# A change to a kernel

A Trainium2 kernel in raw Bass. Each change is traced through the code before it is run; then its result is given, and at the end why.

## The inputs

From the reference program:

~~~python
D_MODEL = 1024
BATCH = 1
SEQ = 1024
DEPTH = 1
D_CONV = 512
CONV_K = 3
N_HEADS = 8
HEAD_DIM = 64
D_ATTN = N_HEADS * HEAD_DIM
N_IDX_HEADS = 8
IDX_DIM = 64
TOPK_MAX = 256
Q_BLOCK = 128
N_BUCKETS = 32
MAX_EXACT = 16
MAX_DISTANCE = 128
D_FF = -(-8 * D_MODEL // (3 * 256)) * 256
EPS = 1e-6
PROJ_SIZES = (
    D_CONV, D_CONV, D_CONV,
    D_ATTN, HEAD_DIM, HEAD_DIM,
    N_IDX_HEADS * IDX_DIM, IDX_DIM,
    N_IDX_HEADS,
    D_MODEL, D_MODEL,
)
N_PROJ = int(sum(PROJ_SIZES))
PROJ_SPLITS = [int(v) for v in np.cumsum(PROJ_SIZES)[:-1]]
DEPTH_2 = 2
N_A = DEPTH_2 // 2
N_B = DEPTH_2 - N_A
EXPAND = 2
A_WIDTH = EXPAND * D_MODEL
POOL_WINDOWS = (2, 4, 8, 16)
N_POOL_GROUPS = len(POOL_WINDOWS)
GROUP_WIDTH = A_WIDTH // N_POOL_GROUPS
N_HEADS_2 = D_MODEL // HEAD_DIM
N_KV_HEADS = max(1, N_HEADS_2 // 8)
GQA_GROUPS = N_HEADS_2 // N_KV_HEADS
B_WIDTH = N_HEADS_2 * HEAD_DIM
WINDOW = 128
BLOCK = 128
NEG_INF = -1e30
_drawn_inputs = setup_inputs
def setup_inputs(seed=0):
    out = dict(first_inputs(seed))
    for name, value in second_inputs(seed + 1).items():
        if name != "x":
            out[name + "_2"] = value
    return out
def setup_inputs(seed=0):
    import zlib
    import numpy as np
    out = dict(_drawn_inputs(seed))
    spreads = {}
    factors = {'b_gate': 8.0,
     'g_ffn': 4.18,
     'g_final': 2.687,
     'norm_g_2': 4.14,
     'ada_b_2': 3.817,
     'a_scale_2': 3.036,
     'kv_norm_g_2': 8.0,
     'kv_ada_b_2': 8.0,
     'b_sinks_2': 37.023,
     'rel_bias_2': 3.197}
    for name, (base, spread) in spreads.items():
        noise = np.random.default_rng([zlib.crc32(name.encode()), seed]).standard_normal(out[name].shape)
        drawn = base * np.exp(spread * noise) if base else spread * noise
        out[name] = __import__('jax').numpy.asarray(drawn.astype(out[name].dtype))
    for name, factor in factors.items():
        out[name] = (out[name] * factor).astype(out[name].dtype)
    return out
~~~

## The kernel

This version passes the check below. Parts that the changes do not touch are left out, as marked.

~~~python
from contextlib import ExitStack
import numpy as np
import concourse.bass as bass
from concourse import mybir
F32 = mybir.dt.float32
FR = mybir.dt.float32r
ALU = mybir.AluOpType
ACT = mybir.ActivationFunctionType
AXX = mybir.AxisListType.X
S = 1024
NT = 8
T = 4096
# ... lines 13 to 28 left out
    def up(self, *events):
        self.n += self.step
        for event in events:
            self.table[event] = (self.name, self.n)
        return self.sem
class Ins:
    def then_inc(self, sem, n):
        return self
# ... lines 37 to 39 left out
    def wait_ge(self, signal, n):
        if signal is not None and self.passed.get(signal.name, 0) < n:
            self.e.wait_ge(signal.sem, n)
            self.passed[signal.name] = n
# ... lines 44 to 47 left out
    def activation(self, *a, **k):
        return self.e.activation(*a, **k) if self.e else Ins()
    def tensor_tensor(self, *a, **k):
        return self.e.tensor_tensor(*a, **k) if self.e else Ins()
# ... lines 52 to 71 left out
    def dma_start(self, *a, **k):
        return self.e.dma_start(*a, **k) if self.e else Ins()
# ... lines 74 to 80 left out
        self.ap, self.before, self.taken = ap, [], 0
# ... lines 82 to 91 left out
class Net:
# ... lines 93 to 96 left out
        self.by = "pool"
        self.sig = {}
        self.units = self.n_blocks = 0
    def tell(self, name, sem, step=1):
        self.sig[name] = Signal(self.table, name, sem, step)
        return self.sig[name]
    def at(self, *event):
        if self.dry:
            return None, 0
        name, n = self.table[event]
        return self.sig[name], n
    def sb(self, name, tile, cols=S, dt=F32, off=0, parts=128):
        key = (name, tile, dt)
        if key not in self.mem:
            self.mem[key] = self.nc.alloc_sbuf_tensor_at(name, [parts, cols], dt, offset=BASE + tile * T + off)
        return self.mem[key]
# ... lines 113 to 118 left out
    def setup(self):
# ... lines 120 to 127 left out
            self.mem["ps"] = [self.nc.alloc_psum_tensor(f"ps{i}", [128, S], F32) for i in range(4)]
# ... lines 129 to 144 left out
        self.st = small("st", 128)
# ... lines 146 to 153 left out
        self.gb = self.sb("gbias", 51, 384, off=2048, parts=32)
# ... lines 155 to 167 left out
        smt = m("sm", 28, cols=off[-1])
        self.SM = [smt[:, off[b]:off[b + 1]] for b in range(NT)]
        self.T1 = m("t1", 34, cols=2048)
# ... lines 171 to 174 left out
        self.OT = m("ot", 8, cols=4096)
# ... lines 176 to 187 left out
        self.bh2 = [m(f"bh2{j}", i, FR) for j, i in enumerate((4, 5, 6, 7, 0, 1, 16, 17))]
        self.bl2 = [m(f"bl2{j}", i, FR) for j, i in enumerate((32, 33, 34, 35, 2, 3, 18, 19))]
# ... lines 190 to 204 left out
        self.kx0, self.kx1, self.vt = m("kx0", 28), m("kx1", 29), m("vt", 30)
        self.K2 = [(m(f"k2h{i}", 8 + 2 * i, FR), m(f"k2l{i}", 9 + 2 * i, FR)) for i in range(2)]
        self.V2 = m("v2f", 12)
        self.nsk = self.sb("nsk", 51, 16, F32, 2816)
        self.T2 = [m(f"t2{i}", 24 + 2 * i, cols=2048) for i in range(2)]
        self.PT2 = [m(f"ptw{i}", t) for i, t in enumerate((13, 14, 15, 31))]
        self.qb = [(m(f"q2h{i}", 20 + i, FR), m(f"q2l{i}", 22 + i, FR)) for i in range(2)]
# ... lines 212 to 219 stand in the diff
        self.gd = self.dram("gdist", [24, 384])
        self.cv = self.dram("cv", [512, S])
        self.gates = self.dram("gates", [2048, S])
        self.xs = self.dram("xs", [S, S])
        self.hd = self.dram("hd", [22 * 128, S])
        self.qd = self.dram("qd", [3072, S])
# ... lines 226 to 231 left out
        self.spare = [m(f"spare{i}", t) for i, t in enumerate((34, 35, 14, 15))]
        self.n2 = Norm("n2", self.XO, t[0], None, None, half(t[3])[:1], None, direct=True)
        self.quot = self.sb("quot", 51, 512)
        self.g1sq = self.sb("g1sq", 51, 256, off=2048)
# ... lines 236 to 241 left out
        self.n5 = five("n5", self.Y)
    def seven(self, name, tiles):
        def parts(i, off, dt, n):
            return self.sb(f"{name}{n}{i}", MAIN + i, 512, dt, off)[:, :]
# ... lines 246 to 271 left out
    def ps(self, key):
        return self.places[key]
# ... lines 274 to 294 left out
    def add_raw(self, name, tile, after=()):
        self.raws.append([(name, self.sb(f"raw{name}", tile)), tuple(after)])
    def add_slot(self, tile, after=()):
# ... lines 298 to 346 left out
        at = {kind: b0 + i for i, kind in enumerate(kinds)}
# ... lines 348 to 381 left out
    def act_w(self, e, key, ahead=6):
        while self.n_act < self.upto(key, ahead):
            b = self.n_act
            kind, u, c, n, pair = self.blocks[b]
            for event in self.slot_free[b]:
                e.wait_ge(*self.at(*event))
            e.wait_ge(*(self.at("raw", u) if kind == "w" else self.at("wsum", b)))
            src = self.raw_of[u][1][:, c:c + n] if kind == "w" else self.block_sum(b)
            e.activation(self.block_hi(b)[:, 0:n], src, ACT.Copy).then_inc(self.sig["whi"].up(("bhi", b)), 1)
            self.n_act += 1
    def block_sums(self, e, b, signal):
        kind, u, c, n, pair = self.blocks[b]
        u, v, at = pair
# ... lines 395 to 417 left out
    def low_w(self, e, who, key, ahead, signal):
        end, at = self.upto(key, ahead), self.made_by[who]
        while at[0] < end:
# ... lines 421 to 435 left out
            e.tensor_tensor(self.block_lo(b)[:, 0:n], src, self.block_hi(b)[:, 0:n].bitcast(F32),
                            ALU.subtract).then_inc(signal.up(("blo", b)), 1)
    def pool_w(self, e, key, ahead=6):
        self.low_w(e, "pool", key, ahead, self.sig["wlo"])
# ... lines 440 to 442 left out
        for _ in self.gemm_steps(e, *a, **k):
            pass
    def gemm_steps(self, e, key, u, acts, halves=(0, 1), col0=0, m=128, hooks={}, end=True, wide=True):
        _, nk, n = self.plan[u]
# ... lines 447 to 475 left out
        for before in half.before:
            e.wait_ge(*self.at("free", before))
        self.takes += 1
        half.before, half.taken = [key], self.takes
# ... lines 480 to 537 left out
        u, at = self.pair(key, w0, w1)
# ... lines 539 to 555 left out
    def act_p1(self, e, key, to, free):
# ... lines 557 to 559 left out
        e.activation(to, self.ps((key, "a")), ACT.Copy).then_inc(self.sig["evac"].up(("p1", key)), 1)
    def dve_uv(self, e, key, o):
# ... lines 562 to 564 left out
        e.tensor_tensor(U, U, self.ps((key, "b")), ALU.subtract).then_inc(vec.up(("U", key), ("free", (key, "b"))), 1)
# ... lines 566 to 573 left out
    def dve_c12(self, e, key, o, to, free=()):
# ... lines 575 to 682 left out
    def act_rstd(self, e, nm, h):
        c = slice(h * 512, h * 512 + 512)
        p = self.ps(("sums", nm.name, h))
        for k in range(2 if nm.two else 1):
            e.wait_ge(*self.at("prod", "rstd", nm.name, h, k))
            marks = [("r", nm.name, h, k)] + ([("free", ("sums", nm.name, h))] if k or not nm.two else [])
            e.activation((nm.R, nm.acc2)[k][:, c], p[:, k * 512:k * 512 + 512], ACT.Copy).then_inc(
# ... lines 690 to 698 left out
    def dve_steps(self, e, nm, p, h, g, lo, hi, shift=None, after=(), turned=False, tiles=None):
# ... lines 700 to 702 left out
        for j in range(NT + 1):
# ... lines 704 to 719 left out
            if k >= 0 and k % 2 == 0:
# ... lines 721 to 727 left out
                if shift is None:
                    e.tensor_tensor(lo[k][:, c], s, hi[k][:, c].bitcast(F32), ALU.subtract).then_inc(
                        self.sig["vlo"].up(*marks), 1)
                else:
                    e.scalar_tensor_tensor(out=lo[k][:, c], in0=s, scalar=shift(k), in1=hi[k][:, c].bitcast(F32),
                                           op0=ALU.add, op1=ALU.subtract).then_inc(self.sig["vlo"].up(*marks), 1)
# ... lines 734 to 738 left out
    def act_steps(self, e, nm, p, h, hi, shift=None, after=(), tiles=None):
        c = slice(h * 512, h * 512 + 512)
        for j in range(NT):
# ... lines 742 to 752 left out
            else:
                e.activation(hi[j][:, c], s, ACT.Copy).then_inc(done(("nhi", nm.name, p, h, j)), 1)
            yield j
    def pool_scaled(self, e, nm, p, h, lo, hi, hooks={}, tiles=range(NT)):
        c = slice(h * 512, h * 512 + 512)
        for j in tiles[1::2]:
            i = self.sc_place(nm, p, j)
            e.wait_ge(*self.at("nhi", nm.name, p, h, j))
            e.tensor_tensor(lo[j][:, c], nm.sc[i % len(nm.sc)], hi[j][:, c].bitcast(F32), ALU.subtract).then_inc(
# ... lines 762 to 767 left out
        for before in first if i < 4 else [("prod", "sq", nm.name, (i - 4) // 8, (i - 4) % 8)]:
# ... lines 769 to 789 left out
    def pe_sums2(self, e, nm, h):
        e.wait_ge(*self.at("rows", nm.name, h))
# ... lines 792 to 828 left out
    def dve_scale(self, e, nm, j, h, g, before=()):
# ... lines 830 to 841 left out
    def block_low(self, e, B, block, i, src, shift=None):
# ... lines 843 to 845 left out
        if shift is None:
            e.tensor_tensor(B.lo[block][i], src, hi, ALU.subtract).then_inc(done, 1)
        else:
            e.scalar_tensor_tensor(out=B.lo[block][i], in0=src, scalar=shift, in1=hi, op0=ALU.add,
                                   op1=ALU.subtract).then_inc(done, 1)
    def act_high(self, e, B, block, i, src, shift=None):
        done = self.sig["ahi"].up(("sethi", B.name, block, i))
        if shift is None:
            e.activation(B.hi[block][i], src, ACT.Copy).then_inc(done, 1)
# ... lines 855 to 868 left out
    def dve_set1(self, e, nm, B, g, after, hooks={}, shift=None):
# ... lines 870 to 875 left out
        for block in ("T1", "T3", "T2", "B22", "T4"):
# ... lines 877 to 880 left out
            for i in range(5):
                if i < 4 and block == "T1":
                    e.wait_ge(*self.at("scaled", nm.name, 1, i))
                    e.tensor_tensor(src[i], x0[i], x1[i], ALU.subtract).then_inc(vec.up(("set", B.name, "T1", i)), 1)
                if i < 4 and block == "T3":
# ... lines 886 to 888 left out
                    if shift is None:
                        e.tensor_tensor(src[i], x1[4 + i], x1[i], ALU.subtract).then_inc(done, 1)
                    else:
                        e.scalar_tensor_tensor(out=src[i], in0=x1[4 + i], scalar=self.dsh[:, i:i + 1], in1=x1[i],
                                               op0=ALU.add, op1=ALU.subtract).then_inc(done, 1)
# ... lines 894 to 901 left out
                if i and block == "T2":
                    e.wait_ge(*self.at("set", B.name, "T2", i - 1))
                    done = vec.up(("set", B.name, "T4", i - 1))
                    if shift is None:
                        e.tensor_tensor(B.f32["T4"][i - 1], src[i - 1], x0[3 + i], ALU.subtract).then_inc(done, 1)
                    else:
                        e.scalar_tensor_tensor(out=B.f32["T4"][i - 1], in0=src[i - 1], scalar=shift(3 + i),
                                               in1=x0[3 + i], op0=ALU.subtract, op1=ALU.subtract).then_inc(done, 1)
# ... lines 910 to 914 left out
    def act_set1(self, e, nm, B, after, hooks={}, shift=None):
# ... lines 916 to 926 left out
    def dve_t1(self, e, i):
# ... lines 928 to 930 left out
        e.tensor_tensor(self.B2.f32["T1"][i], x[:, 0:512], x[:, 512:1024], ALU.subtract).then_inc(
            self.sig["vec"].up(("set", "B2", "T1", i)), 1)
    def dve_t3(self, e, i):
# ... lines 934 to 936 left out
        e.tensor_tensor(x[:, 512:1024], y[:, 512:1024], x[:, 512:1024], ALU.subtract).then_inc(
# ... lines 938 to 944 left out
    def dve_t4(self, e, i):
        e.wait_ge(*self.at("set", "B2", "T2", i))
        e.tensor_tensor(self.B2.f32["T4"][i], self.B2.f32["T2"][i], self.XO[4 + i][:, 0:512], ALU.subtract).then_inc(
# ... lines 948 to 971 left out
    def sp_start(self, e):
        A, C, sig = self.A, self.C, self.sig
        e.dma_start(self.ident[:, :], C["ident"]).then_inc(sig["id"].up(("id",)), 16)
# ... lines 975 to 986 left out
    def act_rows(self, e):
        for name, r in ROWS:
# ... lines 989 to 994 left out
            if n1:
                e.dma_start(self.va[r:r + n1, 0:128], src[0:n1, :]).then_inc(self.sig["rows"].up(("rows",)), 16)
# ... lines 997 to 1008 left out
    def pe_start(self, e):
        h = self.halves
        e.wait_ge(*self.at("id"))
# ... lines 1012 to 1015 left out
        e.wait_ge(*self.at("rows"))
# ... lines 1017 to 1031 left out
    def act_turned(self, e, h, j):
        e.wait_ge(*self.at("prod", "xt", h, j))
        e.activation(self.XT[j][:, h * 512:h * 512 + 512], self.ps(("xt", h, j)), ACT.Copy).then_inc(
# ... lines 1035 to 1148 left out
    def sp_index(self, e):
# ... lines 1150 to 1159 left out
        e.dma_start(self.kt2[0:64, :], self.kt[0:64, :]).then_inc(self.sig["swap0"].up(("first", 0)), 16)
        e.dma_start(self.kt2[64:128, :], self.kt[0:64, :]).then_inc(self.sig["swap0"].up(("swap", 0)), 16)
        self.sp_w(e, ("iq", 1))
        e.wait_ge(*self.at("table"))
        e.dma_start(self.gd, self.gb[0:24, :]).then_inc(self.sig["gst"].up(("gst",)), 16)
# ... lines 1165 to 1168 left out
    def act_k_hi(self, e, i, after):
# ... lines 1170 to 1172 left out
        e.activation(self.KH[:, :], self.kt2[:, :], ACT.Copy).then_inc(self.sig["ahi"].up(("khi", i)), 1)
    def k_lo(self, e, i, signal):
        e.wait_ge(*self.at("khi", i))
        e.tensor_tensor(self.KL[:, :], self.kt2[:, :], self.KH[:, :].bitcast(F32), ALU.subtract).then_inc(
            signal.up(("klo", i)), 1)
    def act_index(self, e):
# ... lines 1179 to 1183 left out
        e.activation(self.kt[0:72, :], self.ps("ik")[0:72, :], ACT.Copy).then_inc(
            self.sig["evac"].up(("kt0",), ("free", "ik")), 1)
        for j in range(4):
# ... lines 1187 to 1190 left out
            e.activation(self.qh[j][:, :], self.ps(("iq", j))[:, :], ACT.Copy).then_inc(
# ... lines 1192 to 1210 left out
    def dve_q_lo(self, e, j):
        e.wait_ge(*self.at("iqh", j))
        e.wait_ge(*self.at("xd", 4 + j))
        e.scalar_tensor_tensor(out=self.ql[j][:, :], in0=self.ps(("iq", j))[:, :], scalar=1.0,
                               in1=self.qh[j][:, :].bitcast(F32), op0=ALU.mult, op1=ALU.subtract).then_inc(
# ... lines 1216 to 1228 left out
        ps = [self.take(e, key, W > 512) for key in keys]
# ... lines 1230 to 1364 left out
    def sp_qkv(self, e):
# ... lines 1366 to 1368 left out
        e.dma_start(self.kt2[0:64, :], self.kt[0:64, :]).then_inc(self.sig["swap1"].up(("first", 1)), 16)
        e.dma_start(self.kt2[64:128, :], self.kt[0:64, :]).then_inc(self.sig["swap1"].up(("swap", 1)), 16)
        for j in range(4):
            self.sp_w(e, ("q", j))
            if j == 1:
                e.wait_ge(*self.at("gst"))
# ... lines 1375 to 1377 left out
    def act_qkv(self, e):
# ... lines 1379 to 1382 left out
        e.activation(self.kt[:, :], self.ps("kv"), ACT.Copy).then_inc(self.sig["evac"].up(("kt1",), ("free", "kv")), 1)
# ... lines 1384 to 1397 left out
    def pool_qkv(self, e):
        self.pool_w(e, "kv")
        self.k_lo(e, 1, self.sig["plo"])
        for j in range(4):
            self.pool_w(e, ("q", j), 4 if j == 3 else 6)
            if j < 3:
                i = self.QT + j
                e.wait_ge(*self.at("qhi", j))
                e.tensor_tensor(self.ql[j][:, :], self.tmp[i % 5][:, :], self.qh[j][:, :].bitcast(F32),
                                ALU.subtract).then_inc(self.sig["plo"].up(("qlo", j), ("tfree", i)), 1)
# ... lines 1408 to 1418 left out
    def act_values(self, e, key, row, after):
# ... lines 1420 to 1422 left out
        e.activation(self.VF[:, :].rearrange("p (i c) -> p i c", c=64),
                     self.ps(key)[:, :].rearrange("p (i c) -> p i c", c=128)[:, :, row:row + 64], ACT.Copy).then_inc(
            self.sig["evac"].up(("values",), ("free", key)), 1)
    def pe_attend(self, e):
        self.pe_values_pads(e, "v1", self.kt, ("kt1",))
        def score(n, late=True):
# ... lines 1429 to 1434 left out
            for part, (s0, s1) in enumerate(self.parts1(b)):
# ... lines 1436 to 1439 left out
                ins.then_inc(self.sig["prod"].up(*(("prod", ("s", n + k, part)) for k in (0, 1))), 1)
# ... lines 1441 to 1495 left out
    def turned1(self, e, n, by, signal):
        b, hd = self.ITEMS1[n]
        for part, i0, i1 in self.turns1(b):
# ... lines 1499 to 1501 left out
            e.wait_ge(*self.at("prod", ("p", n, part)))
            to, src = self.PT[n % 8][:, i0 * 128:i1 * 128], self.ps(("p", n, part))[:, 0:(i1 - i0) * 128]
            ins = e.activation(to, src, ACT.Copy) if by == "act" else e.tensor_copy(to, src)
            ins.then_inc(signal.up(("pt", n, part), ("free", ("p", n, part))), 1)
    def last_of(self, i):
        return max(n for n in range(64) if n % 7 == (59 + i) % 5)
    def act_attend(self, e):
        def shares(n):
            b, hd = self.ITEMS1[n]
            if hd == 7:
# ... lines 1512 to 1514 left out
                e.activation(self.RS[:, :], self.ps(("r", b)), ACT.Copy).then_inc(
# ... lines 1516 to 1518 left out
        def stored(n):
            b, hd = self.ITEMS1[n]
            if n % 2:
                o = self.OT[:, hd // 2 * S + b * 128:hd // 2 * S + b * 128 + 128]
                e.wait_ge(*self.at("pv", n // 2))
                e.activation(o, self.ps(("o", n // 2))[:, 0:128], ACT.Copy).then_inc(
# ... lines 1525 to 1533 left out
        def conv(n):
# ... lines 1535 to 1537 left out
            for j in range(4):
                e.wait_ge(*self.at("chl", j))
                e.activation(self.ch[j][:, :], self.tmp[(self.CH + j) % 5][:, :], ACT.Copy).then_inc(
# ... lines 1541 to 1550 left out
        e.activation(self.qh[3][:, :], self.ps(("q", 3))[:, :], ACT.Copy).then_inc(self.sig["ahi"].up(("qhi", 3)), 1)
# ... lines 1552 to 1556 left out
    def dve_attend(self, e):
# ... lines 1558 to 1605 left out
        e.scalar_tensor_tensor(out=self.ql[3][:, :], in0=self.ps(("q", 3))[:, :], scalar=1.0,
                               in1=self.qh[3][:, :].bitcast(F32), op0=ALU.mult, op1=ALU.subtract).then_inc(
            self.sig["vlo"].up(("qlo", 3), ("free", ("q", 3))), 1)
        pipeline(64, [(0, top_far), (2, share), (0, top_near), (3, self.odd(turned)), (2, self.even(turned))])
    def pool_attend(self, e):
        t1 = self.T1[:, :].rearrange("p (h c) -> p h c", h=8)[:, :, 0:128]
        e.wait_ge(*self.at("t1", 7))
# ... lines 1613 to 1683 left out
    def act_branch(self, e):
        for event in self.ATTENDED:
            e.wait_ge(*self.at(*event))
        for j in range(4):
            e.activation(self.oh[j][:, :], self.OT[:, j * S:j * S + S], ACT.Copy).then_inc(
                self.sig["ahi"].up(("ohi", j)), 1)
        for j0 in range(0, 8, 2):
            for side in (0, 1):
                self.act_w(e, ("branch", side, j0))
                if side:
                    for j in (j0, j0 + 1):
                        e.wait_ge(*self.at("merged", j))
                        e.activation(self.mh[j][:, :], self.merged(j), ACT.Copy).then_inc(
# ... lines 1697 to 1699 left out
    def conv_lo(self, e, j, signal):
        e.wait_ge(*self.at("chi", j))
        e.tensor_tensor(self.cl[j][:, :], self.tmp[(self.CH + j) % 5][:, :], self.ch[j][:, :].bitcast(F32),
                        ALU.subtract).then_inc(signal.up(("clo", j), ("tfree", self.CH + j)), 1)
    def dve_branch(self, e):
# ... lines 1705 to 1708 left out
        for j in range(4):
            e.wait_ge(*self.at("ohi", j))
            e.tensor_tensor(self.ol[j][:, :], self.OT[:, j * S:j * S + S], self.oh[j][:, :].bitcast(F32),
                            ALU.subtract).then_inc(self.sig["vlo"].up(("olo", j)), 1)
# ... lines 1713 to 1722 left out
    def pool_branch(self, e):
# ... lines 1724 to 1727 left out
        for j0 in range(0, 8, 2):
            for side in (0, 1):
                self.pool_w(e, ("branch", side, j0))
                if side:
                    for j in (j0, j0 + 1):
                        i = self.BR + 4 * (j // 2) + j % 2
                        e.wait_ge(*self.at("mhi", j))
                        e.tensor_tensor(self.ml[j][:, :], self.merged(j), self.mh[j][:, :].bitcast(F32),
                                        ALU.subtract).then_inc(self.sig["plo"].up(("mlo", j), ("tfree", i)), 1)
# ... lines 1737 to 1759 left out
    def dve_update(self, e, nm, name, h, j, before, gate=None, squares=True):
# ... lines 1761 to 1806 left out
    def dve_out(self, e):
# ... lines 1808 to 1810 left out
        def t1():
# ... lines 1812 to 1841 left out
    def pe_down(self, e, name, g, W, rows, tiles, places, hooks={}):
# ... lines 1843 to 1864 left out
        self.by = "dve"
# ... lines 1866 to 1872 left out
        self.by = "pool"
    def ada_part(self, f):
        return (f - 4) // 2, (f - 4) % 2
    def pe_ada(self, e, f):
        if not 4 <= f <= 19:
            return
        g, part = self.ada_part(f)
# ... lines 1880 to 1884 left out
        ins.then_inc(self.sig["prod"].up(("prod", ("ada", g, part)), ("prod", ("ada", g))), 1)
    def act_ada(self, e, f):
        if not 4 <= f <= 19:
            return
        g, part = self.ada_part(f)
        e.wait_ge(*self.at("prod", ("ada", g, part)))
        for i in range(4):
            p, k = self.ps(("ada", g, part))[:, i * 128:i * 128 + 128], 8 * g + 4 * part + i
            e.activation(p, p, ACT.Copy, accum_out=self.mod[:, k:k + 1]).then_inc(
# ... lines 1894 to 1944 left out
    def act_ffn(self, e):
# ... lines 1946 to 1955 left out
        e.activation(self.quot[:, :], self.ps(("sums", "n2", 1))[:, 0:512], ACT.Copy).then_inc(
# ... lines 1957 to 2007 left out
    def act_down(self, e, f):
        e.wait_ge(*self.at("hload", f))
        e.activation(self.GP[f][0][:, :], self.GF[f][:, :], ACT.Copy).then_inc(
            self.sig["ahi"].up(("ghi", "down", f)), 1)
    def dve_ffn(self, e):
# ... lines 2013 to 2090 left out
        e.tensor_tensor(self.dsh[:, :], self.mod[:, 4:8], self.mod[:, 0:4], ALU.subtract).then_inc(vec.up(("dsh",)), 1)
# ... lines 2092 to 2105 left out
    def dve_down(self, e, f):
        e.wait_ge(*self.at("ghi", "down", f))
        e.tensor_tensor(self.GP[f][1][:, :], self.GF[f][:, :], self.GP[f][0][:, :].bitcast(F32),
                        ALU.subtract).then_inc(self.sig["vlo"].up(("glo", "down", f)), 1)
# ... lines 2110 to 2123 left out
    def dve_ada(self, e, steps):
        vec = self.sig["vec"]
        for c in steps:
            acc = self.ada_acc[c // 8 % 2]
            w, row = self.ada[c % 2], self.cact[:, c % 8:c % 8 + 1]
            e.wait_ge(*self.at("adaw", c))
            e.wait_ge(*self.at("cact"))
            if c % 8 == 0:
                if c >= 16:
                    e.wait_ge(*self.at("prod", ("ada", c // 8 - 2)))
                e.tensor_scalar(acc[:, :], w[:, :], row, None, ALU.mult).then_inc(vec.up(("adasum", c)), 1)
# ... lines 2135 to 2210 left out
        self.by = "dve"
# ... lines 2212 to 2222 left out
        self.by = "pool"
# ... lines 2224 to 2227 left out
        for part in ((0, 1, 2), (3,)) if g == 3 else ((0, 1, 2, 3),):
# ... lines 2229 to 2345 left out
    def act_u(self, e, t):
# ... lines 2347 to 2350 left out
        e.activation(self.uz(t)[1][:, 0:512], self.ps((key, "a")), ACT.Copy).then_inc(
# ... lines 2352 to 2354 left out
    def act_pooled(self, e, t):
        e.wait_ge(*self.at("pooled", t))
        e.activation(self.PO[t % 4][0][:, :], self.uz(t)[1][:, :], ACT.Copy).then_inc(
            self.sig["ahi"].up(("phi", t)), 1)
    def act_y(self, e, f):
        e.wait_ge(*self.at("prod", ("y", f)))
        done = self.sig["evac"].up(("ycopy", f), ("free", ("y", f)))
        if f < 12:
            for event in [("ystored", f - 1)] if f else map(self.free_of, self.dropped.get("x", ())):
                e.wait_ge(*self.at(*event))
            e.activation(self.tmp[4][:, :], self.ps(("y", f)), ACT.Copy).then_inc(done, 1)
        else:
            e.wait_ge(*self.at("prod", ("uz", 15), "P3"))
            e.activation(self.gy[f][:, :], self.ps(("y", f)), ACT.Copy).then_inc(done, 1)
# ... lines 2369 to 2373 left out
    def act_gated(self, e, f):
        e.wait_ge(*self.at("gated", f))
        e.activation(self.GA[f][0][:, :], self.gy[f][:, :], ACT.Copy).then_inc(self.sig["ahi"].up(("ghi", "pool", f)), 1)
# ... lines 2377 to 2454 left out
    def dve_windows(self, e, t):
# ... lines 2456 to 2473 left out
        e.scalar_tensor_tensor(out=u[:, :], in0=src[:, :], scalar=1.0 / w, in1=u[:, :], op0=ALU.mult,
                               op1=ALU.subtract).then_inc(vec.up(("pooled", t)), 1)
    def dve_pooled(self, e, t):
        H, L = self.PO[t % 4]
        e.wait_ge(*self.at("phi", t))
        e.tensor_tensor(L[:, :], self.uz(t)[1][:, :], H[:, :].bitcast(F32), ALU.subtract).then_inc(
# ... lines 2480 to 2486 left out
    def dve_gated_low(self, e, f):
        e.wait_ge(*self.at("ghi", "pool", f))
        e.tensor_tensor(self.GA[f][1][:, :], self.gy[f][:, :], self.GA[f][0][:, :].bitcast(F32), ALU.subtract).then_inc(
# ... lines 2490 to 2494 left out
    def pe_keys(self, e):
# ... lines 2496 to 2507 left out
        self.pe_halves_of_two(e, ("k2", "v2"), [self.w8(self.A["w_kv_2"], 128 * i) for i in range(2)],
# ... lines 2509 to 2515 left out
        for p, j in enumerate(self.B_ORDER):
            if p == 12:
                self.pe_values_pads(e, "v2t", self.vt, ("vt",))
# ... lines 2519 to 2538 left out
    def b_place_free(self, h):
        return lambda j: [self.POOL_OUT] if j < 6 else [("prod", "v2", 0), ("prod", "v2")][h:h + 1]
    POOLED = ("prod", ("pool", 2, 7))
    POOL_OUT = ("prod", ("pl", 1, 7), 1)
    def sp_keys(self, e):
        self.half_units(e, "pl", 256, self.sp_w)
        self.sp_w(e, "k2")
        self.sp_w(e, "v2")
# ... lines 2547 to 2554 left out
        e.dma_start(self.kx0[64:128, :], self.kx0[0:64, :]).then_inc(self.sig["kx0"].up(("kxt", 0)), 16)
        e.dma_start(self.kx1[0:64, :], self.kx1[64:128, :]).then_inc(self.sig["kx1"].up(("kxt", 1)), 16)
        for p, j in enumerate(self.B_ORDER):
            if p == 3:
                e.wait_ge(*self.at("gst"))
                e.wait_ge(*self.at("prod", "v2"))
                for kv in range(2):
                    self.sp_table(e, f"t2{kv}", self.T2[kv], 8 + 8 * kv)
            if p in (10, 12):
                for q in (p - 10, p - 9):
# ... lines 2565 to 2570 stand in the diff
            if j in self.HALVED:
                self.sp_half(e, j, 0, self.tmpr[i % 5], i)
            elif j < 8:
                for k, row, event in ((i, j, ("bcopy", j)), (i + 1, 16 + j, ("qlow", j))):
                    e.wait_ge(*self.at(*event))
                    e.dma_start(self.qd[row * 128:row * 128 + 128, :], self.tmpr[k % 5][:, :].bitcast(F32)).then_inc(
                        self.sig[f"st{k % 5}"].up(("qd", row), ("t3free", k)), 16)
            else:
                e.wait_ge(*self.at("bcopy", j))
                e.dma_start(self.qd[j * 128:j * 128 + 128, :], self.tmp[i % 5][:, :]).then_inc(
                    self.sig[f"st{i % 5}"].up(("qd", j), ("t3free", i)), 16)
    def b_tile(self, j):
        return {5: 18, 6: 19, 7: 23}.get(j, 2 * j if j < 8 else 2 + j)
    def sp_half(self, e, j, h, tile, i):
        c = slice(h * 512, h * 512 + 512)
        for part, row, event in ((0, j, ("bcopy", j, h)), (1, 16 + j, ("qlow", j, h))):
            e.wait_ge(*self.at(*event))
            e.dma_start(self.qd[row * 128:row * 128 + 128, c], tile[:, part * 512:part * 512 + 512].bitcast(F32)).then_inc(
                self.sig[f"st{i % 5}"].up(("qd", row, h), *([("t3free", i)] if part else [])), 16)
    def act_half(self, e, j, h, tile):
        e.wait_ge(*self.at("prod", ("bq", h, j), h))
        e.activation(tile[:, 0:512], self.ps(("bq", h, j))[:, 0:512], ACT.Copy, scale=0.125).then_inc(
            self.sig["ahi"].up(("bcopy", j, h)), 1)
    def dve_half(self, e, j, h, tile):
        e.wait_ge(*self.at("bcopy", j, h))
        e.scalar_tensor_tensor(out=tile[:, 512:1024], in0=self.ps(("bq", h, j))[:, 0:512], scalar=0.125,
                               in1=tile[:, 0:512].bitcast(F32), op0=ALU.mult, op1=ALU.subtract).then_inc(
            self.sig["vlo"].up(("qlow", j, h), ("free", ("bq", h, j))), 1)
    def sp_queries(self, e, s):
        j, h = s % 8, s // 8
        for part, row in enumerate((j, 16 + j)):
            e.wait_ge(*(self.at("qd", row, h) if j in self.HALVED else self.at("qd", row)))
            e.dma_start(self.q_place(s)[part].bitcast(F32), self.qd[row * 128:row * 128 + 128, h * 512:h * 512 + 512]).then_inc(
                self.sig[f"ld{4 * part + s % 4}"].up((("q2hi", "q2lo")[part], s)), 16)
# ... lines 2605 to 2607 left out
    def b_tmp_free(self, e, i):
        if i >= 5:
            e.wait_ge(*self.at("t3free", 18 if i == 23 else i - 5))
# ... lines 2611 to 2615 left out
    def act_keys(self, e):
# ... lines 2617 to 2646 left out
        self.act_w(e, "v2", 4)
# ... lines 2648 to 2651 left out
        e.wait_ge(*self.at("prod", "v2"))
        e.activation(self.kx0[0:64, :], self.ps("k2")[0:64, :], ACT.Copy).then_inc(self.sig["evac"].up(("kx", 0)), 1)
        e.activation(self.kx1[64:128, :], self.ps("k2")[64:128, :], ACT.Copy).then_inc(
            self.sig["evac"].up(("kx", 1), ("free", "k2")), 1)
        e.activation(self.vt[:, :], self.ps("v2"), ACT.Copy).then_inc(self.sig["evac"].up(("vt",), ("free", "v2")), 1)
        self.act_scaled(e, n4, 3, 1, self.bh2, self.md(24), tiles=self.b_place_free(1))
        self.act_w(e, ("b", 1), 4)
        for p, j in enumerate(self.B_ORDER):
# ... lines 2660 to 2664 left out
            if p == 12:
                e.wait_ge(*self.at("prod", "v2t"))
                e.activation(self.V2[:, :].rearrange("p (k i c) -> p k i c", k=2, c=64),
                             self.ps("v2t")[:, :].rearrange("p (i k c) -> p k i c", k=2, c=64), ACT.Copy).then_inc(
# ... lines 2669 to 2681 left out
            if j < 8:
                e.activation(self.tmpr[i % 5][:, :], self.ps(("b", j)), ACT.Copy, scale=0.125).then_inc(
# ... lines 2684 to 2687 left out
    def act_keys2(self, e, kv):
        e.wait_ge(*self.at("kxt", kv))
        e.activation(self.K2[kv][0][:, :], (self.kx0, self.kx1)[kv][:, :], ACT.Copy).then_inc(
            self.sig["ahi"].up(("k2hi", kv)), 1)
    def dve_keys2(self, e, kv):
        e.wait_ge(*self.at("k2hi", kv))
        e.tensor_tensor(self.K2[kv][1][:, :], (self.kx0, self.kx1)[kv][:, :], self.K2[kv][0][:, :].bitcast(F32),
                        ALU.subtract).then_inc(self.sig["vlo"].up(("k2lo", kv)), 1)
    def dve_keys(self, e):
# ... lines 2697 to 2727 left out
        for j in range(5):
# ... lines 2729 to 2732 left out
            e.scalar_tensor_tensor(out=self.tmpr[lo % 5][:, :], in0=self.ps(("b", j)), scalar=0.125,
                                   in1=self.tmpr[hi % 5][:, :].bitcast(F32), op0=ALU.mult, op1=ALU.subtract).then_inc(
# ... lines 2735 to 2742 left out
    def pool_keys(self, e):
        for event in self.POOL_TMP:
            e.wait_ge(*self.at(*event))
        for h, j in ((0, 0), (0, 2), (0, 4), (0, 6), (1, 0), (1, 2)):
            self.pool_w(e, ("pl", "w", h, j))
        self.pool_scaled(e, self.n4, 0, 0, self.bl, self.bh, tiles=range(4))
        self.pool_w(e, ("pl", "w", 1, 4))
        self.pool_scaled(e, self.n4, 0, 0, self.bl, self.bh, tiles=range(4, 8))
        self.pool_w(e, ("pl", "w", 1, 6))
        self.pool_scaled(e, self.n4, 2, 0, self.bl2, self.bh2, tiles=range(4))
        self.pool_w(e, "v2", 4)
        self.pool_scaled(e, self.n4, 1, 1, self.bl, self.bh)
        self.pool_scaled(e, self.n4, 2, 0, self.bl2, self.bh2, tiles=range(4, 8))
        self.pool_w(e, ("b", 0), 4)
        self.pool_scaled(e, self.n4, 3, 1, self.bl2, self.bh2)
        self.pool_w(e, ("b", 1), 4)
        for p, j in enumerate(self.B_ORDER):
# ... lines 2760 to 2766 left out
                e.wait_ge(*self.at("banded", kv))
                e.affine_select(out=T, in_=T, compare_op=ALU.is_gt, fill=NEG, base=255, pattern=[[0, 8], [-1, 256]],
                                channel_multiplier=-1).then_inc(self.sig["gps"].up(("t2", kv)), 1)
            if p >= 2:
# ... lines 2771 to 2777 stand in the diff
    def each2(self, n):
        m = self.ITEMS2[n][1]
        return [(odd, i, 2 * odd + i, 128 if m == 0 and i == 0 else 0) for odd in (0, 1) for i in (0, 1)]
    def pe_score2(self, e, n):
        j, m = self.ITEMS2[n]
        (QH, QL), (KH, KL) = self.q_place(n // 2), self.K2[j // 4]
        ps = [self.take(e, ("s2", n, odd), ring=self.p_score) for odd in (0, 1)]
        for event in (("q2hi", n // 2), ("q2lo", n // 2), ("k2lo", j // 4)):
            e.wait_ge(*self.at(*event))
        for i in range(2):
# ... lines 2788 to 2790 left out
            for t, (q, kk) in enumerate(((QH, KH), (QH, KL), (QL, KH))):
# ... lines 2792 to 2794 left out
    def pe_window(self, e):
# ... lines 2796 to 2812 left out
        def values(n):
            j, m = self.ITEMS2[n]
            if m % 2 == 0:
                self.take(e, ("o2", n // 2), ring=self.p_out)
            po, P = self.ps(("o2", n // 2)), self.PT2[n % 4]
            e.wait_ge(*self.at("v2"))
# ... lines 2819 to 2838 left out
        def first():
            u = self.unit(("bo", "w", 0, 0), self.w8(self.A["b_w_out_2"][0], 0))
            self.take(e, ("bo", 0, 0), ring=self.p_fill)
            self.opened.add((("bo", 0, 0), "open"))
# ... lines 2843 to 2850 stand in the diff
                    pass
                next(begun)
        pipeline(32, [(-1, score), (-1, fill), (3, turned), (4, values)])
        for _ in begun:
            pass
    def acts_final(self):
# ... lines 2857 to 2871 stand in the diff
            e.wait_ge(*self.at("prod", ("s2", n - 7)))
            self.sp_queries(e, n // 2)
        def early(n):
            for j, at in self.FILL_DONE.items():
                if n == at + 1:
                    self.sp_half(e, j, 1, self.tmpr[4], 24 + 5 * (j - 5))
            if n == 12:
# ... lines 2879 to 2885 stand in the diff
        e.wait_ge(*self.at("xs", j))
        e.dma_start(self.Y[j][:, :], self.xs[j * 128:j * 128 + 128, :]).then_inc(
            self.sig[f"xs{j}"].up(("y", j)), 16)
    def act_exps2(self, e, n):
# ... lines 2890 to 2898 left out
    def turned2(self, e, n, odd, signal):
        c = slice(odd * 512, odd * 512 + 512)
        for event in [("pv2", n - 4)] if n >= 4 else [("prod", "v2"), ("xs", 5), ("xs", 6), ("xs", 7)]:
            e.wait_ge(*self.at(*event))
        e.wait_ge(*self.at("prod", ("p2", n, odd)))
        to, src = self.PT2[n % 4][:, c], self.ps(("p2", n, odd))
        ins = e.tensor_copy(to, src) if signal is self.sig["vec"] else e.activation(to, src, ACT.Copy)
        ins.then_inc(signal.up(("p2t", n, odd), ("free", ("p2", n, odd))), 1)
    def act_window(self, e):
# ... lines 2908 to 2911 left out
            if n % 2 == 0:
                self.turned2(e, n, 0, self.sig["evac"])
        def stored(n):
            j, m = self.ITEMS2[n]
# ... lines 2916 to 2932 stand in the diff
        L, mm = self.tmp[n % 4], self.st2(n)[0]
        e.wait_ge(*self.at("nsk"))
        e.wait_ge(*self.at("t2", j // 4))
        if n >= 4:
            e.wait_ge(*self.at("l2free", n - 4))
        else:
            e.wait_ge(*self.at("t3free", (15, 16, 17, 23)[n]))
# ... lines 2940 to 2947 left out
    def dve_window(self, e):
# ... lines 2949 to 2952 left out
        def early(n):
            for j, at in self.FILL_DONE.items():
# ... lines 2955 to 2961 left out
            if n % 2:
                self.turned2(e, n, 0, vec)
            self.turned2(e, n, 1, vec)
        def stored(n):
# ... lines 2966 to 2972 stand in the diff
        def norm(n):
            L3 = self.tmp[n % 4][:, :].rearrange("p (b c) -> p b c", b=4)
            e.wait_ge(*self.at("share2", n))
            if n == 0:
# ... lines 2977 to 2987 left out
            e.wait_ge(*self.at("exp2", n))
            e.tensor_tensor(sm, sm, es, ALU.add).then_inc(self.sig["gps"].up(("all2", n)), 1)
        def stored_low(n):
            j, m = self.ITEMS2[n]
# ... lines 2992 to 3007 stand in the diff
        acts = self.acts_final()
        W = self.A["b_w_out_2"][0]
        turn = lambda i: lambda: self.pe_turn_out(e, i)
        self.pe_by_halves(e, "bo", lambda j: self.w8(W, 128 * j), acts, 8, 128, {
# ... lines 3012 to 3016 left out
    def pe_turn_out(self, e, i):
        p = self.take(e, ("out", i))
        for j in range(NT):
            e.wait_ge(*self.at("sum", "n5", i // 4, j))
            ins = e.transpose(p[:, j * 128:j * 128 + 128], self.Y[j][:, i * 128:i * 128 + 128], self.ident[:, :])
        ins.then_inc(self.sig["prod"].up(("prod", ("out", i))), 1)
    def sp_final(self, e):
        self.sp_w(e, ("bo", "w", 0, 0))
# ... lines 3025 to 3031 stand in the diff
            self.sig["gfull"].up(("gfull",)), 16)
        store = lambda i: lambda: self.sp_store(e, i)
        self.half_units(e, "bo", 128, self.sp_w, None, {2: store(0), 3: store(1), 4: store(2), 5: store(3)})
        for i in (4, 5, 6, 7):
            self.sp_store(e, i)
    def sp_store(self, e, i):
        e.wait_ge(*self.at("row", i))
        e.dma_start(self.out[0, i * 128:(i + 1) * 128, :], self.os[i % 4][:, :]).then_inc(
            self.sig[f"os{i % 4}"].up(("stored", i)), 16)
    def act_final(self, e):
        for event in self.WINDOWED:
            e.wait_ge(*self.at(*event))
        def row(i):
            if i % 4 == 1:
# ... lines 3046 to 3050 left out
                e.activation(self.os[i % 4][:, :], self.ps(("out", i)), ACT.Copy, scale=r[:, i % 4:i % 4 + 1]).then_inc(
                    self.sig["evac"].up(("rowr", i), ("free", ("out", i))), 1)
        self.half_units(e, "bo", 128, self.act_w, lambda h, j: self.act_square(e, self.n5, j, h, ("sum", "n5", h, j)),
                        {1: lambda: self.act_sums(e, self.n5, 0), 3: lambda: row(1)})
        self.act_sums(e, self.n5, 1)
        row(5)
    def dve_row(self, e, i):
# ... lines 3058 to 3061 left out
        e.wait_ge(*self.at("gfull"))
# ... lines 3063 to 3065 left out
        e.scalar_tensor_tensor(out=self.os[i % 4][:, :], in0=self.ps(("out", i)), scalar=r[:, i % 4:i % 4 + 1],
                               in1=self.gfull[:, :], op0=ALU.mult, op1=ALU.mult).then_inc(
            self.sig["vec"].up(("row", i), ("free", ("out", i))), 1)
    def dve_final(self, e):
        for event in self.WINDOWED:
            e.wait_ge(*self.at(*event))
        row = lambda i: lambda: self.dve_row(e, i)
        self.half_units(e, "bo", 128, None,
                        lambda h, j: self.dve_update(e, self.n5, "bo", h, j, [("y", j)], self.md(40)),
                        {1: lambda: self.dve_sums(e, self.n5, 0, False), 2: row(0), 4: row(2), 5: row(3)})
# ... lines 3076 to 3078 left out
    def pool_row(self, e, i):
        e.wait_ge(*self.at("rowr", i))
        e.wait_ge(*self.at("gfull"))
        e.tensor_tensor(self.os[i % 4][:, :], self.os[i % 4][:, :], self.gfull[:, :], ALU.mult).then_inc(
            self.sig["gps"].up(("row", i)), 1)
    def pool_final(self, e):
        self.half_units(e, "bo", 128, self.pool_w, None, {3: lambda: self.pool_row(e, 1)})
# ... lines 3086 to 3152 left out
    def pool(self, e):
# ... lines 3154 to 3162 left out
        self.pool_out(e)
        self.pool_ffn(e)
        self.pool_join(e)
        self.pool_pool(e)
# ... lines 3167 to 3173 stand in the diff
    mem, known = {}, ({}, {}, [], {}, [], {}, {}, [], [], [], [], {}, [], {})
    count = Net(nc, A, consts, out, mem, known, True)
    count.setup()
    for name in SIGNALS:
        count.tell(name, None)
    for name in LOADS:
        count.tell(name, None, 16)
    for part in (count.pe, count.sp, count.act, count.dve, count.pool):
        part(Engine(None))
    with ExitStack() as ctx:
# ... lines 3184 to 3187 left out
        for name in LOADS:
# ... lines 3189 to 3191 left out
        def _(e):
            net.sp(Engine(e))
        @block.tensor
        def _(e):
            net.pe(Engine(e))
        @block.scalar
        def _(e):
            net.act(Engine(e))
        @block.vector
        def _(e):
            net.dve(Engine(e))
        @block.gpsimd
        def _(e):
# ... lines 3205 to 3234 left out
~~~

## The check

Each version is built for the chip and then run in the instruction-level simulator with its race detector on. The run must end, and the outputs must be finite and agree with the reference within bounds. A version can fail by a data race, a semaphore race, a deadlock, NaN or inf, wrong values, a read of memory that it has not written, or a refusal by the build. The simulator fills memory that was never written with NaN and refuses most reads of bytes that still belong to an earlier tile.

## Change 1, to the kernel above

~~~diff
--- before.py
+++ after.py
@@ -212,8 +212,8 @@
         otile = [4, 5, 6, 7, 0, 1, 16, 17, 32, 33, 34, 35, 2, 3, 18, 19]
         self.o2h = [m(f"o2h{j}", otile[j], FR) for j in range(8)]
         self.o2l = [m(f"o2l{j}", otile[8 + j], FR) for j in range(8)]
-        self.zs = self.sb("zs", 51, 512)
-        self.Y = [m(f"Y{j}", t) for j, t in enumerate((28, 29, 30, 20, 21, 22, 23, 24))]
+        self.zs = [self.sb("zs", 51, 512), m("zsb", 30, cols=512)]
+        self.Y = [m(f"Y{j}", t) for j, t in enumerate((28, 29, 25, 20, 21, 22, 23, 24))]
         self.os = [m(f"os{i}", 8 + i) for i in range(4)]
         self.gfull = m("gfull", 12)
         self.xd = self.dram("xd", [S, S])
@@ -2565,6 +2565,7 @@
                     self.sp_queries(e, q)
             if p == 13:
                 self.sp_z2(e, 0)
+                self.sp_z2(e, 1)
             if p >= 2:
                 self.sp_w(e, ("b", j))
             i = self.b_tile(j)
@@ -2771,7 +2772,7 @@
                 self.pool_w(e, ("b", j), min(6, 32 - 2 * p))
     ITEMS2 = [(j, 2 * h + m) for h in range(2) for j in range(8) for m in range(2)]
     LAST_H = (("prod", ("bq", 0, 7), 0), ("prod", ("bq", 1, 7), 1))
-    FILL_DONE = {5: 5, 6: 12, 7: 19}
+    FILL_DONE = {5: 5, 6: 13, 7: 21}
     def st2(self, n):
         c = (n % 4) * 32
         return [self.st[:, c + 4 * i:c + 4 * i + 4] for i in range(4)]
@@ -2843,8 +2844,8 @@
             yield from self.gemm_steps(e, ("bo", 0, 0), u, self.acts_final(), (0,), wide=False)
         rest, begun = queries(), first()
         def fill(n):
-            k = n % 7
-            for _ in range(k * 8 // 6, (k + 1) * 8 // 6 if k < 6 and n < 20 else 0):
+            k = n % 8
+            for _ in range(k * 8 // 6, (k + 1) * 8 // 6 if k < 6 and n < 24 else 0):
                 next(rest)
             if n >= 24:
                 for _ in rest:
@@ -2857,15 +2858,17 @@
         return [(self.o2h[j], self.o2l[j], [[("z2hi", 8 * h + j), ("z2lo", 8 * h + j)] for h in (0, 1)])
                 for j in range(NT)]
     def sp_z2(self, e, m):
-        e.wait_ge(*(self.at("z2lo", m - 1) if m else self.at("prod", "v2")))
+        e.wait_ge(*(self.at("z2lo", m - 2) if m > 1 else self.at("prod", "v2")))
+        if m == 1:
+            e.wait_ge(*self.at("prod", "v2t"))
         j, h = m % 8, m // 8
         e.wait_ge(*self.at("qd", 8 + j))
-        e.dma_start(self.zs[:, :], self.qd[1024 + j * 128:1152 + j * 128, h * 512:h * 512 + 512]).then_inc(
-            self.sig["zs"].up(("zs", m)), 16)
+        e.dma_start(self.zs[m % 2][:, :], self.qd[1024 + j * 128:1152 + j * 128, h * 512:h * 512 + 512]).then_inc(
+            self.sig[("zs", "zsb")[m % 2]].up(("zs", m)), 16)
     def sp_window(self, e):
         def stored_low(n):
-            if n % 2 and n < 31:
-                self.sp_z2(e, n // 2 + 1)
+            if n % 2 and n < 29:
+                self.sp_z2(e, n // 2 + 2)
         def fetch(n):
             if n % 2 or n < 8:
                 return
@@ -2879,7 +2882,7 @@
                 self.sp_w(e, ("bo", "w", 0, 0), 3)
                 for event in (("k2lo", 0), ("k2lo", 1), ("prod", "v2t")):
                     e.wait_ge(*self.at(*event))
-                for j in range(3):
+                for j in range(2):
                     self.sp_y2(e, j)
         pipeline(32, [(5, stored_low), (0, early), (-6, fetch)])
     def sp_y2(self, e, j):
@@ -2916,17 +2919,16 @@
             if m % 2:
                 e.wait_ge(*self.at(*self.LAST_H[m // 2]))
                 e.wait_ge(*self.at("zmul", n // 2))
-                e.activation(self.o2h[j][:, m // 2 * 512:m // 2 * 512 + 512], self.zs[:, :], ACT.Copy).then_inc(
+                e.activation(self.o2h[j][:, m // 2 * 512:m // 2 * 512 + 512], self.zs[n // 2 % 2][:, :], ACT.Copy).then_inc(
                     self.sig["ahi"].up(("z2hi", n // 2)), 1)
         def early(n):
             for j, at in self.FILL_DONE.items():
                 if n == at:
                     e.wait_ge(*self.at("t3free", 19 if j == 5 else 24 + 5 * (j - 6)))
                     self.act_half(e, j, 1, self.tmpr[4])
-            if n == 11:
-                self.act_w(e, ("bo", "w", 0, 0), 2)
+            if n in (11, 25, 28):
+                self.act_w(e, ("bo", "w", 0, 0), {11: 2, 25: 4, 28: 6}[n])
         pipeline(32, [(3, turned), (5, stored), (0, exps), (0, early)])
-        self.act_w(e, ("bo", "w", 0, 0), 6)
     def dve_top2(self, e, n):
         vec = self.sig["vec"]
         j, m = self.ITEMS2[n]
@@ -2966,7 +2968,8 @@
             if n % 2:
                 e.wait_ge(*self.at("zs", n // 2))
                 e.wait_ge(*self.at("pv2", n))
-                e.tensor_tensor(self.zs[:, :], self.zs[:, :], self.ps(("o2", n // 2)), ALU.mult).then_inc(
+                z = self.zs[n // 2 % 2]
+                e.tensor_tensor(z[:, :], z[:, :], self.ps(("o2", n // 2)), ALU.mult).then_inc(
                     vec.up(("zmul", n // 2), ("free", ("o2", n // 2))), 1)
         pipeline(32, [(2, norm), (5, stored), (0, top), (3, turned), (0, early)])
     def pool_window(self, e):
@@ -2992,16 +2995,15 @@
             if m % 2:
                 hs = slice(m // 2 * 512, m // 2 * 512 + 512)
                 e.wait_ge(*self.at("z2hi", n // 2))
-                e.tensor_tensor(self.o2l[j][:, hs], self.zs[:, :], self.o2h[j][:, hs].bitcast(F32), ALU.subtract).then_inc(
+                e.tensor_tensor(self.o2l[j][:, hs], self.zs[n // 2 % 2][:, :], self.o2h[j][:, hs].bitcast(F32), ALU.subtract).then_inc(
                     self.sig["plo"].up(("z2lo", n // 2)), 1)
         def early(n):
-            if n == 12:
-                self.pool_w(e, ("bo", "w", 0, 0), 2)
+            if n in (12, 26, 29):
+                self.pool_w(e, ("bo", "w", 0, 0), {12: 2, 26: 4, 29: 6}[n])
         e.wait_ge(*self.at("t3free", 15))
         for c in (0, 512):
             e.memset(self.tmp[0][:, c:c + 128], 0.0).then_inc(self.sig["gps"].up(("zero2", c)), 1)
         pipeline(32, [(2, norm), (0, sink), (1, total), (5, stored_low), (0, early)])
-        self.pool_w(e, ("bo", "w", 0, 0), 6)
     WINDOWED = (("pv2", 31), ("z2lo", 15), ("z2hi", 15), ("soft2", 31))
     def pe_final(self, e):
         self.pe_turn_out_wait = None
@@ -3025,7 +3027,7 @@
         for event in self.WINDOWED:
             e.wait_ge(*self.at(*event))
         for j in range(NT):
-            if j >= 3:
+            if j >= 2:
                 self.sp_y2(e, j)
             self.sp_w(e, ("bo", "w", 0, j))
         e.dma_start(self.gfull[:, :], self.A["final_g_2"].rearrange("(a n) -> a n", a=1).to_broadcast([128, S])).then_inc(
@@ -3167,7 +3169,7 @@
         self.pool_keys(e)
         self.pool_window(e)
         self.pool_final(e)
-LOADS = (["rows"] + [f"zl{i}" for i in range(8)] + ["id", "c", "gst", "swap0", "swap1", "t1", "t20", "t21", "kx0", "kx1", "zs", "gfull", "ada0", "ada1"]
+LOADS = (["rows"] + [f"zl{i}" for i in range(8)] + ["id", "c", "gst", "swap0", "swap1", "t1", "t20", "t21", "kx0", "kx1", "zs", "zsb", "gfull", "ada0", "ada1"]
          + [f"{n}{i}" for n in ("xn", "xs", "xl") for i in range(8)] + [f"raw{i}" for i in (0, 1, 2, "x")]
          + [f"st{i}" for i in range(5)] + [f"ld{i}" for i in range(8)] + [f"os{i}" for i in range(4)])
 def program(nc, A, out, consts):
~~~

### Trace

1. Hunks in order.
- Setup: `zs` becomes a list, `zs` (tile 51) and `zsb` (tile 30, 512 columns). `Y[2]` moves from tile 30 to 25.
- `sp_keys`: `sp_z2(e, 1)` is added at p == 13.
- `FILL_DONE` becomes {5: 5, 6: 13, 7: 21}, and `fill` uses `n % 8` and `n < 24`.
- `sp_z2`: waits on m-2, selects the buffer and semaphore by `m % 2`, and m = 1 also waits on `("prod", "v2t")`.
- SP `stored_low`: `n < 29` and `n // 2 + 2`.
- `sp_y2` is early for j = 0, 1 only; `sp_final` loads j >= 2.
- ACT, DVE and Pool index `zs[n // 2 % 2]`.
- `act_w`/`pool_w` for "bo" move from after the pipeline to n = 25/28 and 26/29.
- `LOADS` gains "zsb".

2. Tile 30 before `zsb`. Its printed earlier tenant is `vt`, written by ACT after `v2` and read by PE for "v2t". Could the load of m = 1 overwrite `vt` too soon? `if m == 1: e.wait_ge(*self.at("prod", "v2t"))` comes before the DMA. The Trainium skill states that matmuls complete in program order, so the increment of the last v2t instruction covers the earlier ones. The write of `vt` precedes v2t, as PE takes `("vt",)` as its event. `Y2` no longer lies in tile 30, so no printed tenant follows `zsb`.

3. Can that new wait block SP for ever? `b_tile` gives 0, 2, 4, 6, 8 for j = 0..4, then 10..17 for j = 8..15, then 18, 19, 23 for j = 5, 6, 7. Those numbers fit an order 0..4, 8..15, 5, 6, 7, so j = 15 is at p = 12 and j = 5 at p = 13. `B_ORDER` itself is left out. At p = 12 SP already waits on `("bcopy", 15)`, hence on the PE product of p = 12. PE runs `if p == 12: self.pe_values_pads(e, "v2t", ...)` at that turn, and its visible place at the head of the loop body puts it before the product. So v2t is normally done when SP reaches p = 13. The wait on `("qd", 9)` refers to a store issued at p = 6. No cycle shows.

4. z loop, all trips. m = 0 and 1 are issued in `sp_keys`. `stored_low(1)` issues m = 2 after z2lo 0; `stored_low(3)` issues m = 3 after z2lo 1; `stored_low(15)` issues m = 9 after z2lo 7; `stored_low(27)` issues m = 15 after z2lo 13. Every m from 0 to 15 is loaded once. SP waits on the same z2lo `n // 2` at the same turn as before, so its blocking pattern does not grow.

5. Buffer reuse for m = 2 in `zs[0]`. DVE waits `("zs", 0)`, multiplies in place and signals zmul 0. ACT waits zmul 0, reads and signals z2hi 0. Pool waits z2hi 0, reads and signals z2lo 0. SP waits z2lo 0 before overwriting. The chain covers all three engines and holds for odd m in `zsb`. All consumers use `n // 2 % 2`, which equals m % 2.

6. Semaphores. The two loads in flight are m and m+1, of different parity. The Trainium skill warns that two DMAs in flight on one semaphore can fill each other's count. Here even m uses "zs" and odd m "zsb", eight loads each, up to 128. The load m+2 is issued only after z2lo m, which follows the DVE wait on m. "zsb" is in `LOADS`, so `tell` and the semaphore list know it. `LOADS` grows from 68 to 69 names; `SIGNALS` is left out, and only one name is added.

7. Fill counts. For k = 0..5 the bounds `k * 8 // 6` are 0, 1, 2, 4, 5, 6, 8, which is 8 steps a group. Groups are n = 0..5, 8..13 and 16..21, so 24 steps as before, ending at 5, 13 and 21. `FILL_DONE` names these values. `fill` has pipeline offset -1 on PE, so the third half is finished in PE's turn 20, and ACT waits on it in turn 21.

8. Store and fetch of the late halves. SP stores j at n = at + 1: turns 6, 14, 22. `fetch` runs at offset -6: s = 13 (n = 26) in turn 20, s = 14 in turn 22, s = 15 (n = 30) in turn 24. The qd rows of j = 5, 6, 7 are stored in turns 6, 14, 22, each before its fetch. Is j = 7 too late? Turn 22 precedes turn 24 in SP's program, so the wait on `("qd", 7, 1)` is on an earlier instruction.

9. The `tmpr[4]` chain. ACT for j = 6 at turn 13 waits t3free 24, made by SP's half for j = 5 at turn 6. For j = 7 at turn 21 it waits t3free 29, made in SP turn 14. SP turn 22 waits on ACT turn 21 and DVE's qlow at turn 21. DVE's work there needs PE only up to turn 21. PE's turn 23 takes the fill ring for ("bo", 0, 0) and waits on the free of ("bq", 1, 7), signalled by DVE in turn 21. That is two turns back, so there is no loop.

10. Weights moved into the window. Does `act_w(..., 6)` at n = 28 need a raw load that SP issues only in `sp_final`, after `WINDOWED`? That would deadlock, since z2hi 15 comes later on ACT. `min(6, 32 - 2 * p)` in `pool_keys` for 16 units indicates two blocks a unit counted from the key's first block. So 2, 4 and 6 mean units 0, then 0-1, then 0-2. SP's `sp_w(e, ("bo", "w", 0, 0), 3)` in its turn 12 then covers three units. The body of `sp_w` is left out; the printed argument fits.

11. Slots for these blocks. `act_w` waits `slot_free[b]`. With six or more slots the previous tenants are at worst the blocks of b units 5, 6, 7, whose last PE uses are in the fill ending at n = 5, 13 and 21. Turns 25 and 28 come after. Slot tables are left out. Pool at 26 and 29 waits on "bhi" from ACT at 25 and 28, and PE's first "bo" product needs only unit 0, made at 11/12. The removed trailing calls carried nothing besides this work.

12. `Y[2]` in tile 25. `T2[0]` covers tiles 24 and 25 and is used for j < 4 up to n = 23. `sp_y2(2)` now follows SP's waits on `WINDOWED`, including `("soft2", 31)`, exactly like `Y[7]` in tile 24. DVE reads it after `("y", 2)`. Each j is loaded once: 0, 1 early, 2..7 in the final part. Early `Y[0]` and `Y[1]` in 28 and 29 keep their k2lo waits. The scratch of `n5` is left out, and no printed final tenant sits on 25: `o2h`/`o2l` hold 0-7, 16-19 and 32-35, `os` holds 8-11, `gfull` holds 12.

13. Operands. `z[:, :]` in SBUF times one PSUM input is the same instruction shape as before, and Pool still reads SBUF only. The new buffer adds no space outside tile 30.

14. Weighing. The riskiest new access is the load into `zsb` over `vt`, closed by the wait on `("prod", "v2t")`; its reuse is closed by `self.at("z2lo", m - 2)`. Residual risk lies in unseen raw and slot rules for the earlier "bo" blocks and in unseen tenants of tile 25. The printed lines show no fault, so the forecast is a pass.

Verdict before the run: it passes the check (chance of passing: 83 in 100).

### Result

The version failed with a semaphore race.

~~~text
SemaphoreRace: SP (I-1812) waits for semaphore $166 d_st4 >= 432, which can be met by SP (I-1800) (incremented it to 432) and also by SP (I-1802) (incremented it to 448): on hardware the wait may pass after either.
~~~

## Trying a fix

SP waits for d_st4 >= 432 while its own stores I-1800 (432) and I-1802 (448) may both be in flight. They fit the two parts of `sp_half` for j = 7, issued in turn 22. `sp_queries(15)` in turn 24 waits on part 0 alone before its high-part load. Before the change these stores went out in turn 20, z load 9 followed in turn 22, and SP's wait on z2lo 9 in turn 24 implied that this load had landed, likely with every earlier increment on its engines. Now `FILL_DONE` puts the stores in turn 22, and `n // 2 + 2` issues load 9 in turn 20, ahead of them. A repair has to count both parts. For j = 5 and 6 the `t3free` waits order them, but one edit at the shared wait covers all three, both halves.

~~~diff
--- before.py
+++ after.py
@@ -2601,5 +2601,5 @@
         j, h = s % 8, s // 8
         for part, row in enumerate((j, 16 + j)):
-            e.wait_ge(*(self.at("qd", row, h) if j in self.HALVED else self.at("qd", row)))
+            e.wait_ge(*(self.at("qd", 16 + j, h) if j in self.HALVED else self.at("qd", row)))
             e.dma_start(self.q_place(s)[part].bitcast(F32), self.qd[row * 128:row * 128 + 128, h * 512:h * 512 + 512]).then_inc(
                 self.sig[f"ld{4 * part + s % 4}"].up((("q2hi", "q2lo")[part], s)), 16)
~~~

Both loads of a halved tile now wait for the count of part 1, here 448, so no pair of uncounted stores can meet it. Both stores precede the wait in SP's program, so no cycle arises. Increments beyond a waited count come after `t3free` of the same tile and stay ordered. No semaphore or space is added. The remaining risk is a second fault hidden by this one, in the left-out slot rules or tenants of tile 25. Chance of passing: 85 in 100.

The patched version passed the check.

The run confirms that waiting for part 1 removes the race; the patched version was not run on a chip. This cures the fault: each high-part load now starts after both stores have landed. It gives up the overlap of that load with the low-part store for the second half of j = 7. For j = 5 and 6 it gives up nothing, because other waits already put both stores before the load. The sentence above that a repair has to count both parts was too strict: a separate semaphore for part 1, or a wait for part 0 before part 1 is issued, would also remove this race. That z load 9 protected the old kernel was inferred, and no run tested it.

## Why change 1 failed

A wait for at least a count is sound when an increment it did not count comes after the wait, or after the increments it counted. Two DMAs spread over several engines with no wait between them give neither, because nothing orders one engine against another. The Trainium skill's DMA page states the danger: increments of two DMAs in flight on one semaphore can fill each other's count. A chip could load stale high-part bytes from `qd` (not run).

What protected the pair before was likely the single `zs` chain. SP's wait on z2lo 9 in turn 24 implied that z load 9, issued in turn 22 behind the stores of turn 20, had completed. The same page says that a DMA's semaphore increment lands only after every earlier write from its engine. With every engine's increment for the load in, the pair's increments were in too. The change kept that wait, but the load behind it now precedes the pair.

The trace in hindsight. Step 8 went wrong. It asked only whether the store precedes the fetch: "Turn 22 precedes turn 24 in SP's program, so the wait on `("qd", 7, 1)` is on an earlier instruction." It did not ask what else raises `st4`. Step 6 applied the shared-semaphore warning to `zs` and `zsb` alone, though the new `FILL_DONE` also moved DMAs on `st4`. Step 9 followed `t3free` 24 and 29 but did not notice that no printed wait uses `t3free` 34.

Step 4 rightly found SP's z2lo waits at the same turns, but did not ask what else those waits had proved once each z load was issued a pair of turns earlier. Step 14 was therefore wrong to say that the printed lines show no fault.

`self.sig[f"st{i % 5}"].up(("qd", row, h), *([("t3free", i)] if part else []))` shows that the part 0 event lies 16 below the end of the pair, and `sp_queries` waits for exactly that event. Those lines were enough to raise the suspicion.

To carry over. When a change moves a DMA pair closer to its reader, or moves other DMAs ahead of the pair, check whether both DMAs raise one semaphore and whether the reader waits for the first count only. A wait is sound where every increment that it does not count comes after the wait or after the increments that it counts, or where something orders the whole pair before it. Waiting for the pair's final count leaves only the later increments to check.
